# A change to a kernel

A Trainium2 kernel in raw Bass. Each change is traced through the code before it is run; then its result is given, and at the end why.

## The inputs

From the reference program:

~~~python
D_MODEL = 1024
BATCH = 1
SEQ = 256
DEPTH = 2
DA_HEADS = 4
DA_HEAD_DIM = 64
DA_WIDTH = DA_HEADS * 2 * DA_HEAD_DIM
CONV_CH = 512
CONV_WIDTH = 31
SB_HEADS = 8
SB_HEAD_DIM = 64
SB_WIDTH = SB_HEADS * SB_HEAD_DIM
N_BRANCH = 3
Q_BLOCK = 128
ROPE_THETA = 10000.0
MAX_POS_OFFSET = 1024
EPS = 1e-6
NEG_INF = -1e30
IN_SIZES = (DA_WIDTH, DA_WIDTH, DA_WIDTH, 2 * CONV_CH, SB_WIDTH, SB_WIDTH, SB_WIDTH, N_BRANCH * D_MODEL)
IN_COLS = sum(IN_SIZES)
IN_SPLITS = tuple(int(v) for v in np.cumsum(IN_SIZES)[:-1])
N_EXPERTS = 64
TOP_K = 8
N_GROUPS = 8
TOPK_GROUPS = 4
EXPERT_FF = 256
SHARED_FF = 256
ROUTED_SCALE = 2.5
EXPERT_BLOCK = 128
CTX_LEN = 256
GRID_W = 64
N_EVEN = (DEPTH + 1) // 2
N_ODD = DEPTH // 2
M_HEADS = 4
M_HEAD_DIM = D_MODEL // M_HEADS
M_WIDTH = M_HEADS * M_HEAD_DIM
M_CHUNK = 128
M_CONV = 3
P_WINDOWS = (2, 4, 8, 16)
P_GROUPS = len(P_WINDOWS)
P_GROUP_DIM = D_MODEL // P_GROUPS
P_WIDTH = P_GROUPS * P_GROUP_DIM
AB_WIDTH = M_WIDTH + P_WIDTH
def setup_inputs(seed=0):
    out = dict(first_inputs(seed))
    for name, value in second_inputs(seed + 1).items():
        if name != "x":
            out[name + "_2"] = value
    return out
def setup_inputs(seed=0):
    import zlib
    import numpy as np
    out = dict(_drawn_inputs(seed))
    spreads = {}
    factors = {'norm_mix_g': 4.078,
     'qn_g': 5.141,
     'kn_g': 6.735,
     'lam_q1': 4.167,
     'lam_k1': 6.063,
     'subln_g': 4.576,
     'b_dw': 5.315,
     'conv_ln_g': 6.273,
     'conv_ln_b': 8.0,
     'b_proj_b': 5.381,
     'g_pre_2': 3.778,
     'g_post_2': 7.163,
     'ab_mnorm_2': 22.421,
     'ab_pool_scale_2': 8.0,
     'c_sink_2': 64.0,
     'lam_q2': 2.858}
    for name, (base, spread) in spreads.items():
        noise = np.random.default_rng([zlib.crc32(name.encode()), seed]).standard_normal(out[name].shape)
        drawn = base * np.exp(spread * noise) if base else spread * noise
        out[name] = __import__('jax').numpy.asarray(drawn.astype(out[name].dtype))
    for name, factor in factors.items():
        out[name] = (out[name] * factor).astype(out[name].dtype)
    return out
~~~

## The kernel

This version passes the check below. Parts that the changes do not touch are left out, as marked.

~~~python
import math
from contextlib import ExitStack
import numpy as np
import concourse.bass as bass
# ... lines 5 to 10 stand in the diff
P = 128
D = 1024
# ... lines 13 to 16 left out
LAYERS = 2
EXPERTS = 64
# ... lines 19 to 24 stand in the diff
LAM_INIT = [0.8 - 0.6 * math.exp(-0.3 * l) for l in range(LAYERS)]
PAUSE = "pause"
CONST_COLS = {}
def make_consts():
    p = np.arange(P)
    cols = []
    at = [0]
    def add(name, a):
        a = np.asarray(a, np.float32).reshape(P, -1)
        CONST_COLS[name] = (at[0], a.shape[1])
        at[0] += a.shape[1]
        cols.append(a)
# ... lines 37 to 55 left out
    before = np.where(p[:, None] < p[None, :], 0.0, NEG)
    add("before", np.concatenate([before, np.zeros((P, P)), before], 1))
    add("tri_f", np.where(p[:, None] <= p[None, :], 0.0, NEG))
    add("tri_b", np.where(p[:, None] >= p[None, :], 0.0, NEG))
# ... lines 60 to 65 stand in the diff
    t = np.arange(256)
    band = []
# ... lines 68 to 83 left out
class Signal:
    def __init__(self, sem, name, table, ps):
        self.sem, self.name, self.table, self.ps, self.n = sem, name, table, ps, 0
    def __call__(self, *key, ps=None):
        self.n += 1
# ... lines 89 to 95 stand in the diff
        self.table[key] = (self.sem, self.n)
    def all(self):
        return self.sem, self.n
class Kit:
    def __init__(self, nc, ctx, I, consts, out):
        self.nc, self.ctx, self.I, self.consts, self.out = nc, ctx, I, consts, out
        self.te, self.ac, self.ve, self.gp, self.sp = nc.tensor, nc.scalar, nc.vector, nc.gpsimd, nc.sync
        self.ev, self.ps = {}, {}
        self.pe = Signal(self.sem("matmul_done"), "pe", self.ev, self.ps)
        self.act = Signal(self.sem("act_done"), "act", self.ev, self.ps)
        self.dve = Signal(self.sem("dve_done"), "dve", self.ev, self.ps)
        self.pool = Signal(self.sem("pool_done"), "pool", self.ev, self.ps)
# ... lines 108 to 113 stand in the diff
    def sem(self, name):
        return self.ctx.enter_context(self.nc.semaphore(name))
    def sb(self, name, shape):
        return self.ctx.enter_context(self.nc.sbuf_tensor(name, shape, F32))
    def bank(self, *until, only=None):
        if only is None:
            only = self.rot[self.turn % len(self.rot)]
            self.turn += 1
        for key in self.until[only]:
            sem, value = yield key
            if self.te_seen.get(sem.name, 0) < value:
                self.te.wait_ge(sem, value)
                self.te_seen[sem.name] = value
        self.until[only] = until
        return self.banks[only]
# ... lines 129 to 134 left out
        if self.over or (self.need is not None and self.need not in K.ev):
# ... lines 136 to 142 left out
def run(K, programs, lasting=()):
    programs = [Program(g) for g in programs]
    moved = True
    while moved:
        moved = False
        for p in (*programs, *lasting):
            moved = p.go(K) or moved
    stuck = [p.need for p in programs if not p.over]
    assert not stuck, (stuck, [p.need for p in lasting])
def step(stream):
    got = None
    while True:
        try:
            key = stream.send(got)
# ... lines 157 to 162 left out
    for _ in range(n):
        yield PAUSE
def meet(K, eng, own, name, wait=True):
    K.ev[("end", name, own.name)] = own.all()
    if wait:
        for other in ("pe", "act", "dve", "pool"):
            sem, value = yield ("end", name, other)
            if value > 0 and not (other == "pe" and own.name == "pe"):
                eng.wait_ge(sem, value)
def products(te, o, pairs, first=True, last=True, lax=False):
    for i, (l, r) in enumerate(pairs):
        ins = te.matmul(o, l, r, start=(first and i == 0), stop=(last and i == len(pairs) - 1), skip_group_check=lax)
    return ins
class Arena:
    def __init__(self, K, at=0):
        self.K, self.at = K, at
    def __call__(self, *shape):
        n = int(np.prod(shape))
        a = self.K.ar[:, self.at:self.at + n]
        self.at += n
        assert self.at <= AR_COLS, self.at
        if len(shape) == 2:
            a = a.rearrange("p (a b) -> p a b", a=shape[0])
        if len(shape) == 3:
            a = a.rearrange("p (a b c) -> p a b c", a=shape[0], b=shape[1])
        return a
def memory(K):
    nc, ctx = K.nc, K.ctx
    K.cst = K.sb("cst", [P, K.consts.shape[1]])
    K.ring_t = K.sb("ring", [P, UNITS * UNIT])
    K.xT = K.sb("xT", [P, 8, 512])
    K.hT = K.sb("hT", [P, 4096])
    K.par = K.sb("par", [P, 928])
    K.ar = K.sb("ar", [P, AR_COLS])
    K.banks = [ctx.enter_context(nc.psum_tensor(f"ps{i}", [P, 512], F32)) for i in range(8)]
    K.wdw = [K.sb(f"wdw{l}", [P, 124]) for l in range(LAYERS)]
    K.pmisc = K.sb("pmisc", [P, P])
    K.cosT, K.sinT = K.sb("cosT", [P, 256]), K.sb("sinT", [P, 256])
    K.landed = [K.sem(f"ring_landed{i}") for i in range(UNITS + 1)]
    K.s_more = [[K.sem(f"more_landed{l}{i}") for i in range(2)] for l in range(LAYERS)]
    K.more = [[Signal(K.sem(f"more_{n}{l}"), n, K.ev, K.ps) for n in ("pe", "act", "dve")] for l in range(LAYERS)]
    K.h = K.hT[:, 0:2048].rearrange("p (k t) -> p k t", k=8)
    K.merged = K.hT[:, 2048:4096].rearrange("p (k t) -> p k t", k=8)
    K.ident, K.ones = C(K, "ident"), C(K, "ones")
    at = [0]
# ... lines 208 to 212 left out
    K.craw = col(24).rearrange("p (c k) -> p c k", c=3)
    K.cact = col(24).rearrange("p (c k) -> p c k", c=3)
    K.bmod = [col(48).rearrange("p (j k) -> p j k", j=6) for _ in range(LAYERS)]
    K.bmod2 = [col(24).rearrange("p (j k) -> p j k", j=3) for _ in range(2)]
    K.gmix, K.gffn, K.bprb, K.gpre, K.gpost = [[col(8) for _ in range(2)] for _ in range(5)]
    K.brow = [col(64) for _ in range(LAYERS)]
    K.bgate, K.sink = col(4), col(16)
    K.mods = [col(48).rearrange("p (c j k) -> p c j k", c=1, j=6) for _ in range(LAYERS)]
    K.mods2 = [col(48).rearrange("p (c j k) -> p c j k", c=2, j=3) for _ in range(2)]
    K.neglam, K.sublnS = [[col(1) for _ in range(LAYERS)] for _ in range(2)]
    K.lams, K.lexp = col(4), col(4)
    K.amix, K.affn = [[col(8) for _ in range(LAYERS)] for _ in range(2)]
    K.sc2, K.gt2 = [[col(16).rearrange("p (s k) -> p s k", s=2) for _ in range(2)] for _ in range(2)]
    K.e_x, K.t_x = [[col(MORE) for _ in range(LAYERS)] for _ in range(2)]
    K.e_int = [col(MORE).bitcast(I32) for _ in range(LAYERS)]
    K.n_int = [col(1).bitcast(I32) for _ in range(LAYERS)]
def C(K, name):
    o, n = CONST_COLS[name]
    return K.cst[:, o:o + n]
def k_major(flat, n, k=8):
    return flat[:, 0:k * n].rearrange("p (k n) -> p k n", k=k)
def ring_plan(K):
    I = K.I
# ... lines 236 to 248 left out
    def down(l, e, w2):
# ... lines 250 to 293 left out
    K.loads = []
    for key, units, parts in K.items:
# ... lines 296 to 298 left out
        K.flat[key] = K.ring_t[:, pos * UNIT:(pos + units) * UNIT]
        K.loads.append((key, [x[2] for x in under], [(dst(K.flat[key]), src) for dst, src in parts]))
        pos += units
def sp_program(K):
    sp, landed = K.sp, K.landed
    counts = [0] * len(landed)
    for n, (key, under, parts) in enumerate(K.loads):
# ... lines 306 to 310 left out
        for dst, src in parts:
# ... lines 312 to 319 left out
    arena = Arena(K)
    K.rows, K.lamrow, K.posi = arena(3, P), arena(8, 64), arena(256)
    K.rt0 = arena(1024)
    K.posf, K.ang, K.rn, K.wrap = [arena(256) for _ in range(4)]
    K.xin = K.hT[:, 0:2048].rearrange("p (i d) -> p i d", i=2)
    K.cin = K.hT[:, 2048:4096].rearrange("p (i d) -> p i d", i=2)
    I = K.I
    K.misc, at = [], 0
    K.misc_rows = []
# ... lines 329 to 346 left out
    K.n_rows = at
    K.PM = {k: K.pmisc[:, o:o + n] for k, o, n in K.misc}
def act_params(K):
    ac, I = K.ac, K.I
    def by_feature(v):
        return v.rearrange("(p k) -> p k", k=8)
    def load(dst, src, slow=False):
        K.ac.dma_start(dst, src, allow_slow_non_contiguous=slow).then_inc(K.s_par, 16)
# ... lines 355 to 363 left out
        for dst, n in ((K.gmix, "norm_mix_g"), (K.gffn, "norm_ffn_g"), (K.bprb, "b_proj_b")):
# ... lines 365 to 370 left out
        for dst, n in ((K.gpre, "g_pre_2"), (K.gpost, "g_post_2")):
# ... lines 372 to 377 left out
    for dst, src in K.misc_rows:
        load(dst, src)
def pe_modulation(K, name, l, conds, parts, only=None):
    te, n = K.te, len(conds)
# ... lines 382 to 404 left out
    ac, rt = K.ac, K.rt[name, l]
# ... lines 406 to 416 left out
def dve_modulation(K, name, l, conds, parts, bias, dst, params=False):
    ve, n = K.ve, len(conds)
# ... lines 419 to 433 left out
    te = K.te
# ... lines 435 to 437 left out
    for _ in range(3):
# ... lines 439 to 459 left out
    ac = K.ac
# ... lines 461 to 463 left out
    for _ in range(3):
# ... lines 465 to 483 left out
    ve, own = K.ve, K.dve.all
    mod = dve_modulation(K, "mod", 0, [0], 6, K.bmod[0], K.mods[0], params=True)
    for _ in range(3):
# ... lines 487 to 532 left out
    ac = K.ac
    for k in range(0, 8, 2):
        for key in before(k):
# ... lines 536 to 540 left out
    ac.activation(r, r, ACT.Exp, scale=-0.5).then_inc(*K.act("rstd", tag))
# ... lines 542 to 552 left out
        ins = K.te.matmul(b[:, 0:n], K.ones, sq[:, k, :], start=(k == 0), stop=(k == 7))
    ins.then_inc(*K.pe("norm_sum", tag, ps=b))
def dve_norm(K, tag, c0, n, h, scale, r):
    ve = K.ve
# ... lines 557 to 564 left out
def layer_memory(K):
    arena = Arena(K)
    K.sq8, K.r1 = arena(8, 256), arena(256)
    arena = Arena(K)
    K.qR, K.kR = arena(4, 256), arena(4, 256)
    K.va, K.vc = arena(2, 512), arena(2, 512)
    K.hpad, K.acc = arena(4, 286), arena(4, 256)
    K.qc, K.kc = K.merged[:, 0:4, :], K.merged[:, 4:8, :]
    keep = arena.at
    K.q_raw, K.q_sq, K.q_t1, K.q_r = [[arena(2, 256) for _ in range(2)] for _ in range(4)]
    arena = Arena(K, keep)
    K.oa, K.oc = arena(4, 256), arena(4, 256)
    K.diff = [dict(s=arena(2, 256), a=arena(256), st=arena(8), at=arena(3, P), o=arena(256), r=arena(256))
              for _ in range(2)]
    K.stick_z, K.stick_e = [[arena(384) for _ in range(2)] for _ in range(2)]
    K.lnm, K.lnr = arena(256), arena(256)
    K.rt1 = arena(1024)
    K.ob = K.hpad[:, :, 0:256]
    K.rt = {("mod", 0): K.rt0, ("mod", 1): K.rt1, ("mod2", 0): K.rt1, ("mod2", 1): K.rt1}
    arena = Arena(K)
    K.f_y, K.sg = [arena(256) for _ in range(3)], arena(8, 256)
# ... lines 586 to 701 left out
def dve_projections(K, l):
# ... lines 703 to 719 left out
    for it in range(4):
        turned, pr = (K.qR, K.kR)[it // 2], it % 2
# ... lines 722 to 741 left out
def pool_projections(K, l):
    gp = K.gp
# ... lines 744 to 984 left out
def dve_branches(K, l):
    bias = (lambda name, q: K.bmod[q]) if l == 0 else (lambda name, q: K.bmod2[q])
    dst = (lambda name, q: K.mods[q]) if l == 0 else (lambda name, q: K.mods2[q])
    K.ve.wait_ge(*K.dve.all())
# ... lines 989 to 991 left out
def pe_merge(K, l):
# ... lines 993 to 995 left out
    for br, o in enumerate((K.oa, K.ob, K.oc)):
# ... lines 997 to 1005 left out
        for key in ready[br]:
            te.wait_ge(*(yield key))
# ... lines 1008 to 1059 left out
def pool_merge(K, l):
    K.ev["end", ("branches", l), "pool"] = K.pool.all()
    yield from ()
def moe_memory(K):
# ... lines 1064 to 1083 stand in the diff
        at[0] += n
        return room[:, at[0] - n:at[0]]
# ... lines 1086 to 1090 left out
def pe_moe_start(K, l):
# ... lines 1092 to 1122 left out
    products(te, b[0:64, 128:129], [(K.rep[:, i, :], K.ones[:, 0:1])
                                    for i in range(2)]).then_inc(*K.pe("ranks", l, ps=b))
# ... lines 1125 to 1137 stand in the diff
    ac = K.ac
    yield from act_norm(K, ("ffn", l), 256, 256, K.h, [K.mods[l][:, 0, 3, :]], K.sq8, K.r1,
# ... lines 1140 to 1146 left out
    for i in range(2):
        for q in range(2):
            ac.wait_ge(*(yield ("h_turned", l, i, q)))
            ac.activation(K.hx[:, i, q * 512:(q + 1) * 512], K.ps["h_turned", l, i, q][:, :],
                          ACT.Copy).then_inc(*K.act("hx", l, i, q))
def dve_moe_start(K, l):
    ve, own = K.ve, K.dve.all
    yield from dve_norm(K, ("ffn", l), 256, 256, K.h, [K.affn[l]], K.r1)
    sc, bi, mk, posm, rep = K.sc, K.bi, K.mk, K.posm, K.rep
    s8, gs, rank, cmp1, cmp2, top8, den = K.s8, K.gs8, K.rank, K.cmp1, K.cmp2, K.top8, K.den
    ve.wait_ge(*own())
    ve.wait_ge(*(yield ("scores", l)))
    ve.tensor_tensor(bi, sc, K.brow[l].unsqueeze(1).to_broadcast([P, 2, 64]), ALU.add).then_inc(*K.dve())
# ... lines 1160 to 1163 left out
    ve.tensor_tensor(gs.rearrange("p i g -> p (i g)"), s8[:, :, 0], s8[:, :, 1], ALU.add).then_inc(*K.dve())
    tri8 = C(K, "tri8").rearrange("p (a b) -> p a b", a=8)
    for i in range(2):
# ... lines 1167 to 1172 left out
        ve.tensor_tensor(cmp2[:, i], gb, ga, ALU.is_equal).then_inc(*K.dve())
# ... lines 1174 to 1178 left out
        ve.tensor_reduce(rank[:, i, :], cmp1[:, i], AX, ALU.add).then_inc(*K.dve())
        ve.wait_ge(*own())
        ve.tensor_scalar(gs[:, i, :], rank[:, i, :], 3.5, None, ALU.is_lt).then_inc(*K.dve())
        ve.wait_ge(*own())
        ve.tensor_tensor(mv, bv, ga, ALU.mult).then_inc(*K.dve())
        ve.tensor_scalar(rank[:, i, :], gs[:, i, :], 1.0, 1.0e30, ALU.subtract, ALU.mult).then_inc(*K.dve())
        ve.wait_ge(*own())
        ve.tensor_tensor(mv, mv, rank[:, i, :].unsqueeze(2).to_broadcast([P, 8, 8]), ALU.add).then_inc(*K.dve())
        ve.wait_ge(*own())
        ve.max(top8[:, i, :], mk[:, i, :]).then_inc(*K.dve())
        ve.wait_ge(*own())
        ve.match_replace(rep[:, i, :], top8[:, i, :], mk[:, i, :], -3.0e38).then_inc(*K.dve())
        ve.wait_ge(*own())
        ve.tensor_tensor(rep[:, i, :], mk[:, i, :], rep[:, i, :], ALU.not_equal).then_inc(*K.dve())
    ve.wait_ge(*own())
    ve.tensor_tensor(mk, rep, sc, ALU.mult).then_inc(*K.dve())
    ve.wait_ge(*own())
    ve.tensor_reduce(den, mk, AX, ALU.add).then_inc(*K.dve())
    ve.wait_ge(*own())
    ve.tensor_scalar(den, den, 1e-20, None, ALU.add).then_inc(*K.dve())
    ve.wait_ge(*own())
    ve.reciprocal(den, den).then_inc(*K.dve())
# ... lines 1201 to 1206 stand in the diff
                         ALU.mult).then_inc(*K.dve("shared_g", l, j))
    ve.tensor_tensor(K.below, K.ones, C(K, "from_s"), ALU.subtract).then_inc(*K.dve("chosen", l))
    ve.wait_ge(*(yield ("ranks", l)))
    ps = K.ps["ranks", l]
    ve.scalar_tensor_tensor(posm, ps[:, 0:128].rearrange("p (i e) -> p i e", i=2), 1.0, rep, ALU.add,
                            ALU.mult).then_inc(*K.dve())
    ve.wait_ge(*own())
# ... lines 1214 to 1229 stand in the diff
    b = yield from K.bank(("g", l, p))
    for q in range(2):
# ... lines 1232 to 1240 left out
    for kk in range(8):
        for u in range(2):
            ins = te.matmul(b[BOTH[u], :], K.x_b[:, kk, BOTH[u]], w[u][:, :, kk, :], start=(kk == 0), stop=(kk == 7))
    ins.then_inc(*K.pe("up", l, p, ps=b))
    for u in range(2):
# ... lines 1246 to 1259 stand in the diff
    for u in range(2):
        if p < PAIRS:
            te.wait_ge(*(yield ("ring", "down", l, 2 * p + u)))
            w.append(k_major(K.flat["down", l, 2 * p + u], D, 2))
        else:
            w.append(k_major(K.wbuf[u][1], D, 2))
    for q in range(2):
# ... lines 1267 to 1269 left out
        for j in range(2):
            for u in range(2):
                ins = te.matmul(b[BOTH[u], :], K.t_b[:, j * P + u * SLOTS:j * P + (u + 1) * SLOTS],
                                w[u][:, j, q * 512:(q + 1) * 512], start=(j == 0), stop=(j == 1))
        ins.then_inc(*K.pe("down", l, p, q, ps=b))
    for u in range(2):
# ... lines 1276 to 1287 stand in the diff
    b = yield from K.bank(("listed_sums", l), only=4)
    te.wait_ge(*(yield ("list_nb", l)))
    by_e = K.nb[0:64, 0:1].to_broadcast([64, P])
    products(te, b[:, 0:64], [(by_e, K.below[0:64, 0:64])])
# ... lines 1292 to 1298 stand in the diff
            yield from pe_scatter(K, l, p - 1)
        yield from pe_turn(K, l, p)
# ... lines 1301 to 1307 stand in the diff
    K.until = [(("res", l, 7),) for _ in range(8)]
def act_experts(K, l):
    ac = K.ac
    def gathered(p):
        ac.wait_ge(*(yield ("x_ps", l, p, 0)))
        if p > 0:
            ac.wait_ge(*(yield ("up", l, p - 1)))
        ac.activation(K.x_b[:, 0:4, :], K.ps["x_ps", l, p, 0][:, :].rearrange("p (k s) -> p k s", k=4),
                      ACT.Copy).then_inc(*K.act("x", l, p, 0))
    yield from gathered(0)
    for p in range(PAIRS + 1):
# ... lines 1319 to 1321 left out
        ac.activation(K.u_b, K.ps["up", l, p][:, 0:256], ACT.Silu).then_inc(*K.act("silu", l, p))
        if p < PAIRS:
            yield from gathered(p + 1)
        ac.wait_ge(*(yield ("down", l, p, 0)))
        if p > 0:
# ... lines 1327 to 1369 stand in the diff
    e_x, t_x = K.e_x[l], K.t_x[l]
# ... lines 1371 to 1376 left out
    ve.tensor_tensor(K.upto[0:64, :], K.below[0:64, 0:64], K.ident[0:64, 0:64], ALU.add).then_inc(*K.dve("list_nb", l))
# ... lines 1378 to 1381 left out
    ve.tensor_tensor(nrow, se[:, 1, :], se[:, 0, :], ALU.subtract).then_inc(*K.dve())
    ve.tensor_copy(K.n_int[l], se[:, 1, 63:64]).then_inc(*K.dve())
    ve.tensor_scalar(none, iota[:, 0:MORE], se[:, 1, 63:64], 1.0e6, ALU.is_ge, ALU.mult).then_inc(*K.dve())
    yield PAUSE
    ve.tensor_tensor(over, se[:, 1, :].unsqueeze(1).to_broadcast([P, MORE, 64]),
                     iota[:, 0:MORE].unsqueeze(2).to_broadcast([P, MORE, 64]), ALU.is_le).then_inc(*K.dve())
    yield PAUSE
    ve.wait_ge(*own())
    ve.tensor_reduce(e_x, over, AX, ALU.add).then_inc(*K.dve())
    yield PAUSE
    ve.wait_ge(*own())
    ve.tensor_tensor(over, over, nrow.unsqueeze(1).to_broadcast([P, MORE, 64]), ALU.mult).then_inc(*K.dve())
    yield PAUSE
    ve.wait_ge(*own())
    ve.tensor_reduce(t_x, over, AX, ALU.add).then_inc(*K.dve())
    ve.wait_ge(*own())
    ve.tensor_tensor(t_x, iota[:, 0:MORE], t_x, ALU.subtract).then_inc(*K.dve())
    ve.wait_ge(*own())
    ve.tensor_scalar(t_x, t_x, 1.0, float(SLOTS), ALU.add, ALU.mult).then_inc(*K.dve())
    ve.wait_ge(*own())
    ve.tensor_tensor(t_x, t_x, none, ALU.add).then_inc(*K.dve())
    ve.tensor_scalar(e_x, e_x, float(EXPERTS - 1), None, ALU.min).then_inc(*K.dve())
    ve.wait_ge(*own())
    ve.tensor_copy(K.e_int[l], e_x).then_inc(*K.dve("listed", l))
    ve.wait_ge(*own())
    yield PAUSE
def dve_experts(K, l):
    ve = K.ve
    def gathered(p):
        ve.wait_ge(*(yield ("x_ps", l, p, 1)))
        if p > 0:
# ... lines 1413 to 1420 stand in the diff
        ve.wait_ge(*(yield ("silu", l, p)))
# ... lines 1422 to 1439 stand in the diff
    a, b = K.wbuf[x % 2]
    for dst, n, k in ((a[:, 0, :], "w1", 8), (a[:, 1, :], "w3", 8), (b, "w2", 2)):
        src = K.I[n][l][bass.ds(e, 1), :, :].rearrange("a (p k) f -> p (a k f)", k=k)
        sp.dma_start(dst, src).then_inc(K.s_more[l][x % 2], 16)
# ... lines 1444 to 1448 left out
def more_blocks(K, l):
    for sig in (K.pe, K.act, K.dve):
        K.sp.wait_ge(*sig.all())
    total = K.nc.values_load(K.n_int[l][0:1, 0:1], min_val=0, max_val=MORE)
# ... lines 1453 to 1459 stand in the diff
                    if eng is not K.te or sig is not pe:
                        eng.wait_ge(*sig.all())
# ... lines 1462 to 1465 left out
    chain(1)
# ... lines 1467 to 1487 stand in the diff
        te.wait_ge(*landed[q])
    for kk in range(8):
        for u in range(2):
            w13 = K.wbuf[u][0].rearrange("p m (k f) -> p m k f", k=8)
            ins = te.matmul(g1[BOTH[u], :], K.x_b[:, kk, BOTH[u]], w13[:, :, kk, :], start=(kk == 0), stop=(kk == 7))
# ... lines 1493 to 1501 stand in the diff
        for j in range(2):
            for u in range(2):
                w2 = k_major(K.wbuf[u][1], D, 2)
                ins = te.matmul(bank[BOTH[u], :], K.t_b[:, j * P + u * SLOTS:j * P + (u + 1) * SLOTS],
                                w2[:, j, q * 512:(q + 1) * 512], start=(j == 0), stop=(j == 1))
# ... lines 1507 to 1515 stand in the diff
    g0, g1, o0, o1 = K.banks[4:8]
    ac.wait_ge(*(yield ("b_x_ps", l, x, 0)))
    ac.activation(K.x_b[:, 0:4, :], g0[:, :].rearrange("p (k s) -> p k s", k=4), ACT.Copy).then_inc(*act("b_x", l, x, 0))
    ac.wait_ge(*(yield ("b_up", l, x)))
    ac.activation(K.u_b, g1[:, 0:256], ACT.Silu).then_inc(*act("b_silu", l, x))
    ac.wait_ge(*(yield ("b_down", l, x, 0)))
    ac.activation(K.o_b[:, 0:512], o0[:, :], ACT.Copy).then_inc(*act("b_o", l, x, 0))
# ... lines 1523 to 1545 stand in the diff
    K.sq8b, K.r1b = arena(8, 512), arena(512)
    arena = Arena(K)
# ... lines 1548 to 1556 left out
    keep = arena.at
# ... lines 1558 to 1581 left out
def dve_scales2(K, l):
# ... lines 1583 to 1586 left out
    K.ve.wait_ge(*K.dve.all())
# ... lines 1588 to 1611 left out
def act_scan(K):
# ... lines 1613 to 1615 left out
    ac.activation(K.g16[0:16, :], K.ps["g16_ps",][0:16, :], ACT.Copy).then_inc(*K.act("g16"))
# ... lines 1617 to 1622 left out
    for d in range(2):
        if d == 1:
            ac.wait_ge(*(yield ("scan_turned", 0)))
        ac.wait_ge(*K.act.all())
        ac.activation(e, K.gates[0:4, 2 * d + 1, :], ACT.Abs).then_inc(*K.act())
        ac.wait_ge(*K.act.all())
        ac.activation(e, e, ACT.Exp, scale=-1.0).then_inc(*K.act())
        yield PAUSE
        ac.wait_ge(*K.act.all())
# ... lines 1632 to 2006 left out
def pool_heads(K):
    gp = K.gp
# ... lines 2009 to 2011 left out
def pe_project_norm(K, tag, n, pairs, sq):
# ... lines 2013 to 2016 left out
    for k in range(8):
        b = yield from K.bank(("pn_y", tag, k))
        products(te, b[:, 0:n], pairs(k)).then_inc(*K.pe("pn_ps", tag, k, ps=b))
        if k > 0:
            te.wait_ge(*(yield ("pn_sq", tag, k - 1)))
            te.matmul(tot[:, 0:n], K.ones, sq[(k - 1) % 2], start=(k == 1), stop=False,
                      skip_group_check=True).then_inc(*K.pe("pn_add", tag, k - 1))
    te.wait_ge(*(yield ("pn_sq", tag, 7)))
    te.matmul(tot[:, 0:n], K.ones, sq[1], start=False, stop=True,
              skip_group_check=True).then_inc(*K.pe("pn_add", tag, 7, ps=tot))
# ... lines 2027 to 2073 left out
def pe_attention_start(K):
    te, h = K.te, K.h2
    hx = h[:, :, 256:512]
# ... lines 2077 to 2144 left out
def pe_gate_z(K):
    te, hx = K.te, K.h2[:, :, 256:512]
# ... lines 2147 to 2215 left out
def dve_head(K, chs, own_bank, gates):
# ... lines 2217 to 2219 left out
    for n, ch in enumerate(chs):
        for u in range(2):
# ... lines 2222 to 2232 left out
            ve.tensor_reduce(st[:, 0, :], s, AX, ALU.max).then_inc(*K.dve())
# ... lines 2234 to 2281 left out
def dve_attention(K):
# ... lines 2283 to 2285 left out
    for i in range(2):
        for k0 in (0, 4):
            ve.wait_ge(*(yield ("out_turned", i, k0)))
            dst = K.xo[:, i, :].rearrange("p (d k) -> p k d", k=8)[:, k0:k0 + 4, :]
# ... lines 2290 to 2317 left out
    yield from meet(K, K.ve, K.dve, ("experts", l))
def pool_layer(K, l):
# ... lines 2320 to 2325 stand in the diff
    yield from pe_heads(K)
    yield from pe_about(K)
# ... lines 2328 to 2347 left out
def build(nc, I, consts, out):
    with ExitStack() as ctx:
# ... lines 2350 to 2357 left out
        loads = Program(sp_program(K))
        run(K, [pe_start(K), act_start(K), dve_start(K)], [loads])
# ... lines 2360 to 2366 stand in the diff
w_proj_a w_dw b_dw conv_ln_g conv_ln_b w_proj_b b_proj_b w_proj_c w_out w_router b_router w1 w3 w2 ws1 ws3 ws2
# ... lines 2368 to 2385 left out
~~~

## The check

Each version is built for the chip and then run in the instruction-level simulator with its race detector on. The run must end, and the outputs must be finite and agree with the reference within bounds. A version can fail by a data race, a semaphore race, a deadlock, NaN or inf, wrong values, a read of memory that it has not written, or a refusal by the build. The simulator fills memory that was never written with NaN and refuses most reads of bytes that still belong to an earlier tile. The race detector takes semaphore waits and drains, with what follows from them, as order. Queue order serves between TensorE's matmuls and transposes, except in the row-tile case below; on another engine it does not order a compute instruction's write after an earlier compute instruction's read, whatever the distance. It also counts as data races, when nothing orders them, two engines on one PSUM bank and 32-partition quadrant, reads included; two matmuls from different row tiles of one tiling mode into one bank and quadrant; and two Pool instructions in which different Q7 cores both read or both write the same 16 partitions, the cores being counted from each operand's start partition. A wait on an engine's compute instruction covers its earlier compute instructions. Most reads of SBUF or PSUM bytes last written under another tensor's name are refused, padding included.

## Change 1, to the kernel above

~~~diff
--- before.py
+++ after.py
@@ -5,6 +5,7 @@
 from concourse import mybir
 F32 = mybir.dt.float32
 I32 = mybir.dt.int32
+U32 = mybir.dt.uint32
 ALU = mybir.AluOpType
 ACT = mybir.ActivationFunctionType
 AX = mybir.AxisListType.X
@@ -19,6 +20,7 @@
 PAIRS = EXPERTS // 2
 SLOTS = 64
 MORE = 32
+NO_TOKEN = 4096.0
 LN_EXP = "natural_log_exp_and_others"
 AR_COLS = 15976
 BOTH = (slice(0, SLOTS), slice(SLOTS, P))
@@ -60,6 +62,8 @@
     inv = (np.float32(10000.0) ** (-np.arange(0, 64, 2, dtype=np.float32) / np.float32(64))).astype(np.float32)
     add("inv", inv[p % 32][:, None])
     add("iota", np.broadcast_to(np.arange(64)[None, :], (P, 64)))
+    add("token", p[:, None] + np.array([[0.0, P]]) - NO_TOKEN)
+    add("token_row", np.broadcast_to((np.arange(256) - NO_TOKEN)[None, :], (P, 256)))
     add("eps", np.full((P, 1), EPS))
     a8 = np.arange(8)
     add("tri8", np.broadcast_to((a8[None, :] < a8[:, None]).astype(np.float32).reshape(1, 64), (P, 64)))
@@ -89,7 +93,8 @@
         if key:
             assert key not in self.table, key
             self.table[key] = (self.sem, self.n)
-            self.ps[key] = ps
+            if ps is not None:
+                self.ps[key] = ps
         return self.sem, 1
     def also(self, *key):
         assert key not in self.table, key
@@ -108,6 +113,7 @@
         self.s_c, self.s_x = self.sem("cond_landed"), self.sem("x_landed")
         self.s_par, self.s_out = self.sem("params_landed"), self.sem("out_written")
         self.n_par = 0
+        self.n_gather = [0, 0]
         self.until = [() for _ in range(8)]
         self.rot, self.turn, self.te_seen = list(range(8)), 0, {}
         self.items, self.flat = [], {}
@@ -1064,20 +1070,28 @@
     arena = Arena(K)
     K.mk, K.posm = arena(2, 64), arena(2, 64)
     K.count, K.below = arena(1), arena(P)
+    K.tok_w = arena(2, 64, 2)
+    K.slot, K.slot_row = arena(PAIRS + 1, 2), arena(PAIRS + 1).bitcast(U32)
     keep = arena.at
     K.sc, K.bi, K.rep = arena(2, 64), arena(2, 64), arena(2, 64)
     K.s8, K.gs8, K.rank = arena(16, 8), arena(2, 8), arena(2, 8)
     K.cmp1, K.cmp2 = arena(2, 8, 8), arena(2, 8, 8)
     K.top8, K.den = arena(2, 8), arena(2)
+    arena = Arena(K, keep + 1024)
+    K.f_s, K.wT = [arena(2, P) for _ in range(2)], [arena(256) for _ in range(2)]
+    K.u_b, K.g_b, K.o_b, K.t_b = arena(256), arena(256), arena(1024), arena(256)
+    K.more_one, K.more_at, K.more_tok_w = arena(2, 64), arena(2, 2), arena(2, 2, 2)
+    K.more_pick = arena(2, 2, 2 * 64)
+    K.wbuf = [[arena(2, 2048), arena(2048)], [arena(2, 2048), K.hT[:, 0:2048]]]
     arena = Arena(K, keep)
-    K.f_s, K.f_w = [arena(2, P) for _ in range(2)], [arena(2, P) for _ in range(2)]
-    K.x_b, K.u_b, K.g_b, K.o_b, K.t_b = arena(8, P), arena(256), arena(256), arena(1024), arena(512)
-    K.more_one, K.more_at = arena(2, 64), None
-    K.more_pick = arena(2, 2, 2 * 64)
-    K.more_at = arena(2, 4)
-    K.wbuf = [[arena(2, 2048), arena(2048)], [arena(2, 2048), K.hT[:, 0:2048]]]
+    K.x_b = arena(8, P)
     K.gs, K.ss = [K.ar[:, n:n + 512].rearrange("p (j t) -> p j t", j=2) for n in (AR_COLS - 1024, AR_COLS - 512)]
     K.hx = K.hT[:, 2048:4096].rearrange("p (i d) -> p i d", i=2)
+    K.x_g = [K.hT[:, 2048:3072], K.hT[:, 3072:4096]]
+    K.y_s = K.hT[:, 0:2048].rearrange("p (i d) -> p i d", i=2)
+    K.hx_rows = K.nc.dram_tensor("hx_rows", (256, D), F32).ap()
+    K.s_hx, K.s_gather = K.sem("hx_rows_kept"), [K.sem(f"gathered{i}") for i in range(2)]
+    K.s_beyond = [K.sem(f"beyond_gathered{l}") for l in range(LAYERS)]
     room = K.wbuf[0][0].rearrange("p a n -> p (a n)")
     at = [0]
     def take(n):
@@ -1125,13 +1139,12 @@
     w2 = k_major(K.flat["down", l, EXPERTS], D, 2)
     te.wait_ge(*(yield ("ring", "down", l, EXPERTS)))
     te.wait_ge(*(yield ("shared_g", l, 1)))
-    for k in range(8):
-        if k % 2 == 0:
-            yb = yield from K.bank(only=k // 2)
-        o = yb[:, (k % 2) * 256:(k % 2) * 256 + 256]
+    for n in range(4):
+        i, q = divmod(n, 2)
+        yb = yield from K.bank(only=n)
         for j in range(2):
-            ins = te.matmul(o, w2[:, j, k::8], K.gs[:, j, :], start=(j == 0 and k % 2 == 0), stop=False,
-                            skip_group_check=True)
+            ins = te.matmul(yb[:, :], K.gs[:, j, i * P:(i + 1) * P], w2[:, j, q * 512:(q + 1) * 512], start=(j == 0),
+                            stop=False, skip_group_check=True)
     ins.then_inc(*K.pe("shared_down", l))
     K.pe.also("used", "down", l, EXPERTS)
 def act_moe_start(K, l):
@@ -1201,6 +1214,9 @@
     ve.wait_ge(*own())
     for i in range(2):
         ve.tensor_scalar(mk[:, i, :], mk[:, i, :], den[:, i:i + 1], 2.5, ALU.mult, ALU.mult).then_inc(*K.dve())
+        ve.tensor_copy(K.tok_w[:, i, :, 0], C(K, "token")[:, i:i + 1].to_broadcast([P, 64])).then_inc(*K.dve())
+    ve.wait_ge(*own())
+    ve.tensor_copy(K.tok_w[:, :, :, 1], mk).then_inc(*K.dve())
     for j in range(2):
         ve.wait_ge(*(yield ("shared_silu", l, j)))
         ve.tensor_tensor(K.gs[:, j, :], K.ss[:, j, :], K.ps["shared_up", l, j][:, 256:512],
@@ -1214,16 +1230,24 @@
     ve.tensor_scalar(posm, posm, -1.0, None, ALU.add).then_inc(*K.dve("places", l))
     ve.tensor_copy(K.count[0:64, :], ps[0:64, 128:129]).then_inc(*K.dve("count", l))
     ve.wait_ge(*own())
-def pe_gather(K, l, p):
+def pe_slots(K, l, p, b, at):
     te, s = K.te, K.f_s[p % 2]
+    te.wait_ge(*(yield ("select", l, p)))
+    for u in range(2):
+        for i in range(2):
+            r = K.tok_w[:, i, 2 * p + u, :] if p < PAIRS else K.more_tok_w[:, u, i, :]
+            ins = te.matmul(b[BOTH[u], at:at + 2], s[:, i, BOTH[u]], r, start=(i == 0), stop=(i == 1))
+    K.ps["slot_ps", l, p] = b[:, at:at + 2]
+    return ins
+def pe_gathered(K, l, p):
+    te = K.te
     for q in range(2):
         b = yield from K.bank(("x", l, p, q))
         if q == 0:
-            te.wait_ge(*(yield ("select", l, p)))
+            te.wait_ge(*(yield ("gathered", l, p)))
         for k in range(4):
             c = (4 * q + k) * P
-            for i in range(2):
-                ins = te.matmul(b[:, k * P:(k + 1) * P], K.hx[:, i, c:c + P], s[:, i, :], start=(i == 0), stop=(i == 1))
+            ins = te.transpose(b[:, k * P:(k + 1) * P], K.x_g[p % 2][:, c:c + P], K.ident)
         ins.then_inc(*K.pe("x_ps", l, p, q, ps=b))
 def pe_up(K, l, p):
     te = K.te
@@ -1246,14 +1270,16 @@
         if p < PAIRS:
             K.pe.also("used", "up", l, 2 * p + u)
 def pe_turn(K, l, p):
-    te, w = K.te, K.f_w[p % 2]
-    b = yield from K.bank(("t", l, p))
+    te = K.te
+    b = yield from K.bank(*([("t", l, p), ("slot", l, p + 2)] if p + 2 <= PAIRS else [("t", l, p)]))
+    if p + 2 <= PAIRS:
+        yield from pe_slots(K, l, p + 2, b, 256)
     te.wait_ge(*(yield ("g", l, p)))
     for j in range(2):
-        te.transpose(b[:, j * P:(j + 1) * P], K.g_b[:, j::2], K.ident)
-    for i in range(2):
-        ins = te.transpose(b[:, 256 + i * P:256 + (i + 1) * P], w[:, i, :], K.ident)
+        ins = te.transpose(b[:, j * P:(j + 1) * P], K.g_b[:, j::2], K.ident)
     ins.then_inc(*K.pe("turned", l, p, ps=b))
+    if p + 2 <= PAIRS:
+        K.pe.also("slot_ps", l, p + 2)
 def pe_down(K, l, p):
     te = K.te
     w = []
@@ -1276,12 +1302,13 @@
         if p < PAIRS:
             K.pe.also("used", "down", l, 2 * p + u)
 def pe_scatter(K, l, p):
-    te, yb = K.te, K.banks[0:4]
+    te = K.te
+    te.wait_ge(*(yield ("w_turned", l, p)))
     for q in range(2):
         te.wait_ge(*(yield ("o", l, p, q)))
-    for k in range(8):
-        ins = te.matmul(yb[k // 2][:, (k % 2) * 256:(k % 2) * 256 + 256], K.o_b[:, k::8], K.t_b[:, 256:512], start=False,
-                        stop=False, skip_group_check=True)
+        for i in range(2):
+            ins = te.matmul(K.banks[2 * i + q][:, :], K.wT[p % 2][:, i * P:(i + 1) * P], K.o_b[:, q * 512:(q + 1) * 512],
+                            start=False, stop=False, skip_group_check=True)
     ins.then_inc(*K.pe("scattered", l, p))
 def pe_listing(K, l):
     te = K.te
@@ -1292,7 +1319,12 @@
     products(te, b[:, 64:128], [(by_e, K.upto[0:64, :])]).then_inc(*K.pe("list_sums", l, ps=b))
 def pe_experts(K, l):
     K.rot, K.turn = [4, 5, 6, 7], 0
-    yield from pe_gather(K, l, 0)
+    b = yield from K.bank(("slot", l, 0), ("slot", l, 1))
+    for p in range(2):
+        ins = yield from pe_slots(K, l, p, b, 2 * p)
+    ins.then_inc(*K.pe("slot_ps", l, 0))
+    K.pe.also("slot_ps", l, 1)
+    yield from pe_gathered(K, l, 0)
     for p in range(PAIRS + 1):
         yield from pe_up(K, l, p)
         if p > 0:
@@ -1301,7 +1333,7 @@
         if p == 4:
             yield from pe_listing(K, l)
         if p < PAIRS:
-            yield from pe_gather(K, l, p + 1)
+            yield from pe_gathered(K, l, p + 1)
         yield from pe_down(K, l, p)
     yield from pe_scatter(K, l, PAIRS)
     K.rot, K.turn = list(range(8)), 0
@@ -1327,43 +1359,49 @@
             ac.wait_ge(*(yield ("scattered", l, p - 1)))
         ac.activation(K.o_b[:, 0:512], K.ps["down", l, p, 0][:, :], ACT.Copy).then_inc(*K.act("o", l, p, 0))
 def dve_select(K, l, p):
-    ve, s, w = K.ve, K.f_s[p % 2], K.f_w[p % 2]
+    ve, s = K.ve, K.f_s[p % 2]
     iota = C(K, "iota")
     if p >= 2:
-        ve.wait_ge(*(yield ("x_ps", l, p - 2, 1)))
-        ve.wait_ge(*(yield ("turned", l, p - 2)))
+        ve.wait_ge(*(yield ("slot_ps", l, p - 2)))
     if p == PAIRS:
-        choose(K, K.dve, (K.posm, K.mk, K.e_x[l], K.t_x[l]), 0, s, w, K.more_one,
-               K.more_pick.rearrange("p b a (i e) -> p b a i e", i=2), K.more_at)
-        K.dve.also("select", l, p)
-        return
-    for u in range(2):
-        e = 2 * p + u
-        for i in range(2):
-            at = K.posm[:, i, e:e + 1]
-            ins = ve.tensor_scalar(s[:, i, BOTH[u]], iota, at, None, ALU.is_equal).then_inc(*K.dve())
-            ve.tensor_scalar(w[:, i, BOTH[u]], iota, at, K.mk[:, i, e:e + 1], ALU.is_equal,
-                             ALU.mult).then_inc(*K.dve())
+        choose(K, K.dve, (K.posm, K.mk, K.e_x[l], K.t_x[l]), 0, s)
+    else:
+        for u in range(2):
+            for i in range(2):
+                ve.tensor_scalar(s[:, i, BOTH[u]], iota, K.posm[:, i, 2 * p + u:2 * p + u + 1], None,
+                                 ALU.is_equal).then_inc(*K.dve())
     K.dve.also("select", l, p)
-def choose(K, dve, lists, x0, s, w, one, pick, at):
+def slot_rows(K, dve, p, ps):
+    K.ve.tensor_copy(K.slot[:, p, :], ps).then_inc(*dve())
+    return K.ve.tensor_scalar(K.slot_row[:, p:p + 1], ps[:, 0:1], NO_TOKEN, None, ALU.add).then_inc(*dve())
+def dve_slots(K, l, p):
+    K.ve.wait_ge(*(yield ("slot_ps", l, p)))
+    slot_rows(K, K.dve, p, K.ps["slot_ps", l, p])
+    K.dve.also("slot", l, p)
+def weights_turned(K, dve, p, w):
+    K.ve.wait_ge(*dve.all())
+    K.ve.tensor_scalar(w, C(K, "token_row"), K.slot[:, p, 0:1], K.slot[:, p, 1:2], ALU.is_equal, ALU.mult).then_inc(*dve())
+def choose(K, dve, lists, x0, s):
     ve, iota = K.ve, C(K, "iota")
+    one, at = K.more_one, K.more_at
+    pick = K.more_pick.rearrange("p b a (i e) -> p b a i e", i=2)
     posm, mk, e_x, t_x = lists
     for b in range(2):
         x, n = x0 + b, slice(b * SLOTS, (b + 1) * SLOTS)
         ve.tensor_scalar(one[:, b], iota, e_x[:, x:x + 1], None, ALU.is_equal).then_inc(*dve())
+        ve.tensor_copy(K.more_tok_w[:, b, :, 0], C(K, "token")).then_inc(*dve())
         for a, src in enumerate((posm, mk)):
             ve.wait_ge(*dve.all())
             ve.tensor_tensor(pick[:, b, a], src, one[:, b].unsqueeze(1).to_broadcast([P, 2, 64]),
                              ALU.mult).then_inc(*dve())
             ve.wait_ge(*dve.all())
-            ve.tensor_reduce(at[:, b, 2 * a:2 * a + 2], pick[:, b, a], AX, ALU.add).then_inc(*dve())
+            dst = at[:, b, :] if a == 0 else K.more_tok_w[:, b, :, 1]
+            ve.tensor_reduce(dst, pick[:, b, a], AX, ALU.add).then_inc(*dve())
         ve.wait_ge(*dve.all())
-        ve.tensor_scalar(at[:, b, 0:2], at[:, b, 0:2], t_x[:, x:x + 1], None, ALU.subtract).then_inc(*dve())
+        ve.tensor_scalar(at[:, b, :], at[:, b, :], t_x[:, x:x + 1], None, ALU.subtract).then_inc(*dve())
         ve.wait_ge(*dve.all())
         for i in range(2):
             ve.tensor_scalar(s[:, i, n], iota, at[:, b, i:i + 1], None, ALU.is_equal).then_inc(*dve())
-            ve.tensor_scalar(w[:, i, n], iota, at[:, b, i:i + 1], at[:, b, 2 + i:3 + i], ALU.is_equal,
-                             ALU.mult).then_inc(*dve())
 def dve_listing(K, l):
     ve, own, iota = K.ve, K.dve.all, C(K, "iota")
     nb, t1, se, none, nrow, over = K.nb, K.t1, K.se, K.none, K.nrow, K.over
@@ -1413,8 +1451,11 @@
             ve.wait_ge(*(yield ("up", l, p - 1)))
         ve.tensor_copy(K.x_b[:, 4:8, :], K.ps["x_ps", l, p, 1][:, :].rearrange("p (k s) -> p k s",
                                                                                k=4)).then_inc(*K.dve("x", l, p, 1))
-    ve.wait_ge(*(yield ("hx", l, 1, 1)))
-    yield from dve_select(K, l, 0)
+    for p in range(2):
+        yield from dve_select(K, l, p)
+    for p in range(2):
+        yield from dve_slots(K, l, p)
+    yield from dve_select(K, l, 2)
     yield from gathered(0)
     listing = dve_listing(K, l)
     for p in range(PAIRS + 1):
@@ -1422,18 +1463,43 @@
         if p > 0:
             ve.wait_ge(*(yield ("turned", l, p - 1)))
         ve.tensor_tensor(K.g_b, K.u_b, K.ps["up", l, p][:, 256:512], ALU.mult).then_inc(*K.dve("g", l, p))
-        if p < PAIRS:
-            yield from dve_select(K, l, p + 1)
+        if p >= 2:
+            ve.wait_ge(*(yield ("scattered", l, p - 2)))
+        weights_turned(K, K.dve, p, K.wT[p % 2])
+        K.dve.also("w_turned", l, p)
         ve.wait_ge(*(yield ("turned", l, p)))
         if p > 0:
-            ve.wait_ge(*(yield ("scattered", l, p - 1)))
-        ve.tensor_copy(K.t_b, K.ps["turned", l, p][:, :]).then_inc(*K.dve("t", l, p))
+            ve.wait_ge(*(yield ("down", l, p - 1, 1)))
+        ve.tensor_copy(K.t_b, K.ps["turned", l, p][:, 0:256]).then_inc(*K.dve("t", l, p))
+        if p + 2 <= PAIRS:
+            yield from dve_slots(K, l, p + 2)
         if 4 <= p < 10:
             yield from step(listing)
+        if p + 3 <= PAIRS:
+            yield from dve_select(K, l, p + 3)
         if p < PAIRS:
             yield from gathered(p + 1)
         ve.wait_ge(*(yield ("down", l, p, 1)))
+        if p > 0:
+            ve.wait_ge(*(yield ("scattered", l, p - 1)))
         ve.tensor_copy(K.o_b[:, 512:1024], K.ps["down", l, p, 1][:, :]).then_inc(*K.dve("o", l, p, 1))
+def pool_experts(K, l):
+    gp = K.gp
+    for i in range(2):
+        for q in range(2):
+            gp.wait_ge(*(yield ("hx", l, i, q)))
+    gp.dma_start(K.hx_rows.rearrange("(i p) d -> p i d", i=2), K.hx).then_inc(K.s_hx, 16)
+    gp.wait_ge(K.s_hx, 16 * (l + 1))
+    for p in range(PAIRS + 1):
+        gp.wait_ge(*(yield ("slot", l, p)))
+        if p >= 2:
+            gp.wait_ge(*(yield ("x_ps", l, p - 2, 1)))
+        fetch_rows(K, p, K.x_g[p % 2]).then_inc(K.s_gather[p % 2], 16)
+        K.n_gather[p % 2] += 16
+        K.ev["gathered", l, p] = (K.s_gather[p % 2], K.n_gather[p % 2])
+def fetch_rows(K, p, dst):
+    return K.gp.indirect_dma_start(dst, None, K.hx_rows, bass.IndirectOffsetOnAxis(ap=K.slot_row[:, p:p + 1], axis=0),
+                                   bounds_check=255, oob_is_err=False)
 def sp_load_more(K, l, x):
     sp, e_int = K.sp, K.e_int[l]
     e = sp.value_load(e_int[0:1, x:x + 1], min_val=0, max_val=EXPERTS - 1)
@@ -1453,7 +1519,7 @@
     def chain(q):
         with K.nc.If(total > 2 * q):
             landed = [sp_load_more(K, l, x) for x in (2 * q, 2 * q + 1)]
-            run(K, [pe_beyond(K, l, 2 * q, landed), act_beyond(K, l, 2 * q), dve_beyond(K, l, 2 * q)])
+            run(K, [pe_beyond(K, l, 2 * q, landed), act_beyond(K, l, 2 * q), dve_beyond(K, l, 2 * q), pool_beyond(K, l, 2 * q)])
             pe, act, dve = K.more[l]
             for eng, own in ((K.te, None), (K.ac, act), (K.ve, dve), (K.gp, None), (K.sp, None)):
                 for sig in (pe, act, dve):
@@ -1467,21 +1533,20 @@
     for eng in (K.te, K.ac, K.ve, K.gp, K.sp):
         for x in range(2):
             eng.wait_ge(*K.ev["more_w", l, x])
-def beyond_tiles(K):
-    pick = K.o_b[:, 0:512].rearrange("p (b a i e) -> p b a i e", b=2, a=2, i=2)
-    one = K.f_s[1].rearrange("p i n -> p (i n)")[:, 0:P].rearrange("p (b n) -> p b n", b=2)
-    at = K.f_w[1][:, 0, 0:8].rearrange("p (b n) -> p b n", b=2)
-    return K.f_s[0], K.f_w[0], one, pick, at
 def pe_beyond(K, l, x, landed):
-    te, pe = K.te, K.more[l][0]
-    s, w = beyond_tiles(K)[0:2]
+    te, pe, s = K.te, K.more[l][0], K.f_s[0]
     g0, g1, o0, o1 = K.banks[4:8]
     te.wait_ge(*(yield ("b_select", l, x)))
+    for u in range(2):
+        for i in range(2):
+            ins = te.matmul(g0[BOTH[u], 0:2], s[:, i, BOTH[u]], K.more_tok_w[:, u, i, :], start=(i == 0), stop=(i == 1))
+    ins.then_inc(*pe("b_slot_ps", l, x))
+    te.wait_ge(*(yield ("b_slot", l, x)))
+    te.wait_ge(*(yield ("b_gathered", l, x)))
     for q, b in enumerate((g0, o0)):
         for k in range(4):
             c = (4 * q + k) * P
-            for i in range(2):
-                ins = te.matmul(b[:, k * P:(k + 1) * P], K.hx[:, i, c:c + P], s[:, i, :], start=(i == 0), stop=(i == 1))
+            ins = te.transpose(b[:, k * P:(k + 1) * P], K.x_g[0][:, c:c + P], K.ident)
         ins.then_inc(*pe("b_x_ps", l, x, q))
     for q in range(2):
         te.wait_ge(*(yield ("b_x", l, x, q)))
@@ -1493,9 +1558,7 @@
     ins.then_inc(*pe("b_up", l, x))
     te.wait_ge(*(yield ("b_g", l, x)))
     for j in range(2):
-        te.transpose(g0[:, j * P:(j + 1) * P], K.g_b[:, j::2], K.ident)
-    for i in range(2):
-        ins = te.transpose(g0[:, 256 + i * P:256 + (i + 1) * P], w[:, i, :], K.ident)
+        ins = te.transpose(g0[:, j * P:(j + 1) * P], K.g_b[:, j::2], K.ident)
     ins.then_inc(*pe("b_turned", l, x))
     te.wait_ge(*(yield ("b_t", l, x)))
     for q, bank in enumerate((o0, o1)):
@@ -1507,9 +1570,9 @@
         ins.then_inc(*pe("b_down", l, x, q))
     for q in range(2):
         te.wait_ge(*(yield ("b_o", l, x, q)))
-    for k in range(8):
-        ins = te.matmul(K.banks[k // 2][:, (k % 2) * 256:(k % 2) * 256 + 256], K.o_b[:, k::8], K.t_b[:, 256:512],
-                        start=False, stop=False, skip_group_check=True)
+        for i in range(2):
+            ins = te.matmul(K.banks[2 * i + q][:, :], K.wT[0][:, i * P:(i + 1) * P], K.o_b[:, q * 512:(q + 1) * 512],
+                            start=False, stop=False, skip_group_check=True)
     ins.then_inc(*pe("b_scattered", l, x))
 def act_beyond(K, l, x):
     ac, act = K.ac, K.more[l][1]
@@ -1523,23 +1586,44 @@
 def dve_beyond(K, l, x):
     ve, dve = K.ve, K.more[l][2]
     g0, g1, o0, o1 = K.banks[4:8]
-    s, w, one, pick, at = beyond_tiles(K)
-    choose(K, dve, (K.posm, K.mk, K.e_x[l], K.t_x[l]), x, s, w, one, pick, at)
+    choose(K, dve, (K.posm, K.mk, K.e_x[l], K.t_x[l]), x, K.f_s[0])
     dve.also("b_select", l, x)
+    ve.wait_ge(*(yield ("b_slot_ps", l, x)))
+    slot_rows(K, dve, PAIRS, g0[:, 0:2])
+    dve.also("b_slot", l, x)
+    weights_turned(K, dve, PAIRS, K.wT[0])
     ve.wait_ge(*(yield ("b_x_ps", l, x, 1)))
     ve.tensor_copy(K.x_b[:, 4:8, :], o0[:, :].rearrange("p (k s) -> p k s", k=4)).then_inc(*dve("b_x", l, x, 1))
     ve.wait_ge(*(yield ("b_silu", l, x)))
     ve.tensor_tensor(K.g_b, K.u_b, g1[:, 256:512], ALU.mult).then_inc(*dve("b_g", l, x))
     ve.wait_ge(*(yield ("b_turned", l, x)))
-    ve.tensor_copy(K.t_b, g0[:, :]).then_inc(*dve("b_t", l, x))
+    ve.tensor_copy(K.t_b, g0[:, 0:256]).then_inc(*dve("b_t", l, x))
     ve.wait_ge(*(yield ("b_down", l, x, 1)))
     ve.tensor_copy(K.o_b[:, 512:1024], o1[:, :]).then_inc(*dve("b_o", l, x, 1))
-def dve_residual(K, l):
+def pool_beyond(K, l, x):
+    K.gp.wait_ge(*(yield ("b_slot", l, x)))
+    fetch_rows(K, PAIRS, K.x_g[0]).then_inc(K.s_beyond[l], 16)
+    K.ev["b_gathered", l, x] = (K.s_beyond[l], 8 * x)
+def act_sum(K, l):
+    for i in range(2):
+        K.ac.activation(K.y_s[:, i, 0:512], K.banks[2 * i][:, :], ACT.Copy).then_inc(*K.act("y", l, i, 0))
+    yield from ()
+def pe_sum(K, l):
     for k in range(8):
-        o = K.banks[k // 2][:, (k % 2) * 256:(k % 2) * 256 + 256]
-        x = K.xT[:, k, 256:512]
+        b = K.banks[4 + k // 2]
+        for i in range(2):
+            if k == 0:
+                for q in range(2):
+                    K.te.wait_ge(*(yield ("y", l, i, q)))
+            ins = K.te.transpose(b[:, (k % 2) * 256 + i * P:(k % 2) * 256 + (i + 1) * P], K.y_s[:, i, k::8], K.ident)
+        ins.then_inc(*K.pe("y_turned", l, k))
+def dve_sum(K, l):
+    for i in range(2):
+        K.ve.tensor_copy(K.y_s[:, i, 512:1024], K.banks[2 * i + 1][:, :]).then_inc(*K.dve("y", l, i, 1))
+    for k in range(8):
+        K.ve.wait_ge(*(yield ("y_turned", l, k)))
+        o, x = K.banks[4 + k // 2][:, (k % 2) * 256:(k % 2) * 256 + 256], K.xT[:, k, 256:512]
         K.ve.scalar_tensor_tensor(x, o, K.mods[l][:, 0, 5, k:k + 1], x, ALU.mult, ALU.add).then_inc(*K.dve("res", l, k))
-    yield from ()
 def second_memory(K):
     K.h2 = K.hT[:, :].rearrange("p (k t) -> p k t", k=8)
     arena = Arena(K)
@@ -2320,6 +2404,7 @@
     yield from meet(K, K.gp, K.pool, ("before", l), wait=l == 0)
     yield from pool_projections(K, l)
     yield from pool_merge(K, l)
+    yield from pool_experts(K, l)
     yield from meet(K, K.gp, K.pool, ("experts", l))
 def pe_second(K):
     yield from pe_pools(K)
@@ -2360,7 +2445,7 @@
         for l in range(LAYERS):
             run(K, [pe_layer(K, l), act_layer(K, l), dve_layer(K, l), pool_layer(K, l)], [loads])
             more_blocks(K, l)
-            run(K, [dve_residual(K, l)])
+            run(K, [pe_sum(K, l), act_sum(K, l), dve_sum(K, l)])
         run(K, [pe_second(K), act_second(K), dve_second(K), pool_second(K)], [loads])
         assert loads.over, loads.need
 _INS = """x c positions w_mod b_mod norm_mix_g norm_ffn_g w_in qn_g kn_g lam_q1 lam_k1 lam_q2 lam_k2 subln_g
~~~

### Trace

1. Hunks in order.
 - Constants: `U32`, `NO_TOKEN`, and "token" [P,2] and "token_row" [P,256] in `cst`. `Signal` keeps `ps` only when given. `n_gather` is added.
 - `moe_memory`: adds `tok_w`, `slot`, `slot_row`, `wT`, `more_tok_w`, `x_g`, `y_s`, DRAM `hx_rows` and semaphores; moves `f_s`, `u_b`, `wbuf`; `f_w` goes.
 - `pe_moe_start`: shared down product now writes token-major into banks 0-3.
 - `dve_moe_start`: fills `tok_w`.
 - `pe_slots` and `pe_gathered` replace `pe_gather`; `pe_turn` carries slots at columns 256:258; `pe_scatter` uses `wT`.
 - DVE: `dve_select`, `slot_rows`, `weights_turned`, `choose` and the `dve_experts` order change.
 - Pool: `pool_experts`, `fetch_rows`, `pool_beyond`.
 - Beyond programs follow the same scheme; `beyond_tiles` goes.
 - `dve_residual` becomes `pe_sum`, `act_sum`, `dve_sum`, using banks 0-3 as source and 4-7 as destination. `build` runs them.

2. Space in `ar`. Head: 128+128+1+128+256+66+33 = 740, so `keep` is 740. The second arena starts at 1764: `f_s` 512 and `wT` 512 reach 2788; 256+256+1024+256 reach 4580; 128+4+8+512 reach 5232; `wbuf` adds 4096+2048+4096 and reaches 15472 columns. The limit is 15976, a gap of 504 columns or 2016 bytes. The routing scratch from 740 takes 384+128+16+16+256+16+2 = 818, below the 1024 gap, so `f_s` misses it. `x_b` at 740 covers that scratch, but `gathered(0)` follows "slot", which follows the DVE's selection and so the end of routing. This fits.

3. Is the slot product sound? `pe_slots` multiplies a one-hot `s` by `tok_w`, holding token-4096 and weight. An empty slot gives 0 and 0. `slot_row` then becomes 4096, above `bounds_check=255`, and `oob_is_err=False` skips it, so `x_g` keeps earlier bytes. Those are `hx` or earlier gathers, finite and written under `hT`. `weights_turned` compares 0 with values in -4096..-3841, finds no match, and gives weight 0. Empty slots contribute nothing.

4. Does the gather overwrite `hx` too early? `pool_experts` waits for all four "hx" events, stores `K.hx`, then `gp.wait_ge(K.s_hx, 16 * (l + 1))` holds until the full count, 16 then 32. The Trainium skill's DMA page says the full increment means that all data landed. For p=0 and 1 nothing else reads `x_g`. For p=2, `("x_ps", l, 0, 1)` frees `x_g[0]`. At p=32, `("x_ps", l, 30, 1)` does. Each parity has its own semaphore, and its next gather follows PE's use of the previous one. Closed.

5. Loop order. PE emits up p, scatter p-1, turn p, gathered p+1, down p. Turn p emits slots p+2, which need "select" p+2. DVE makes selects 0, 1 and 2 before the loop and select p+3 in trip p. At p=0, select 3 waits `slot_ps` 1, signalled before the loop. At p=15, select 18 waits `slot_ps` 16, emitted in turn 14. At p=29, select 32 runs `choose`, after the listing stepped in trips 4 to 9. Gathered p+1 needs "slot" p+1, made in trip p-1. No cycle appears.

6. Reuse in the loop. `wT[p % 2]` waits "scattered" p-2. `t_b` waits "down" p-1, 1. The upper half of `o_b` waits "scattered" p-1. The turn's bank holds slots and transposes, and its `until` lists both "t" and "slot". DVE reads only after the last transpose of that bank, since `also("slot_ps", ...)` follows the increment. In the first slot bank both pairs finish before `ins.then_inc`. These hold.

7. Beyond blocks. `pool_beyond` records `8 * x`; `chain(1)` gives x=2, hence 16, and the next gives 32, matching one 16 per nested block. PE waits "b_slot" before transposing into g0, so DVE's read of g0 precedes that write. The first suspicion, a zero wait value at x=0, closes because `chain(1)` is the first call.

8. The sums at the end. ACT reads banks 0 and 2, DVE reads banks 1 and 3, so they keep to different banks. PE waits "y" for all four parts at k=0. The destination is `b = K.banks[4 + k // 2]`, columns `(k % 2) * 256` onward.
 - k=0: two transposes into bank 4, columns 0:256, then the increment ("y_turned", l, 0).
 - k=1: two transposes into bank 4, columns 256:512. The only `wait_ge` in `pe_sum` is under `if k == 0`, so nothing holds this.
 - k=6 and k=7 share bank 7 likewise.

9. Can DVE read bank 4 while k=1 is being written? `dve_sum` issues `K.ve.wait_ge(*(yield ("y_turned", l, k)))`. The key for k=0 holds the PE count just after k=0; each k raises the count by one. At that count DVE starts `scalar_tensor_tensor` with `o` in bank 4, columns 0:256, all 128 partitions. PE's k=1 writes cover all 128 partitions of bank 4. PE has no wait on "res" 0, and DVE's wait does not cover k=1. The Trainium skill's PSUM page makes any two engines on one bank and 32-partition quadrant at once a collision, at disjoint columns too. Could `bank()` guard it? `pe_sum` takes `K.banks` directly, so no `until` is consulted. The pair is unordered in both directions, four times per layer.

10. Weighing. The gather, slot and weight paths close on their waits, and the arena fits. The pair in step 9 is unordered by any printed line, and `build` runs these three programs unconditionally for every layer, so a detector that goes by order should meet it in layer 0. The values themselves look right. The forecast is a PSUM bank conflict between `pe_sum` at odd k and `dve_sum` at the preceding even k.

Verdict before the run: it fails with a data race (chance of passing: 4 in 100).

### Result

The version failed with a data race.

~~~text
PsumBankConflict: PSUM bank conflict (core 0): DVE READ(ps4) and the earlier PE WRITE(ps4) both use PSUM bank 4, partitions 0-31, and nothing orders them: the earlier instruction is PE instruction #2516 and engine DVE is only synchronized with PE instructions through #2514.
Prior Instruction I-9097 :  PE Matmult out=[dt.float32@ps4_set+384:[[512, 128], [1, 128]]] in=[dt.float32@cst_set:[[4612, 128], [1, 128]], dt.float32@hT_set+1025:[[4096, 128], [8, 128]]] start_tensor_calc=True stop_tensor_calc=True is_transpose=True tile_size=(128, 128) tile_position=(0, 0)  update:S[matmul_done]++1
Current Instruction I-9111 : DVE TensorScalarPtr wait:S[matmul_done]>=430 out=[dt.float32@xT_set+256:[[4096, 128], [1, 256]]] in=[dt.float32@ps4_set:[[512, 128], [1, 256]], dt.float32@par_set+460:[[928, 128], [1, 1]], dt.float32@xT_set+256:[[4096, 128], [1, 256]]] op0=AluOpType.mult reverse0=False op1=AluOpType.add reverse1=False apply_transpose=False is_tensor_scalar_addr=False is_scalar_tensor_tensor=True is_tensor_tensor_scan=False negate_second_output=False  update:S[dve_done]++1
~~~

## Trying a fix

Steps 8 and 9 found it. `hT_set+1025` written to `ps4_set+384` is the i=1, k=1 transpose, PE #2516. DVE's k=0 sum reads `ps4_set` after `matmul_done>=430`, covering PE only through #2514. Each read must wait for its bank's odd k.

~~~diff
--- before.py
+++ after.py
@@ -1622,5 +1622,5 @@
         K.ve.tensor_copy(K.y_s[:, i, 512:1024], K.banks[2 * i + 1][:, :]).then_inc(*K.dve("y", l, i, 1))
     for k in range(8):
-        K.ve.wait_ge(*(yield ("y_turned", l, k)))
+        K.ve.wait_ge(*(yield ("y_turned", l, k | 1)))
         o, x = K.banks[4 + k // 2][:, (k % 2) * 256:(k % 2) * 256 + 256], K.xT[:, k, 256:512]
         K.ve.scalar_tensor_tensor(x, o, K.mods[l][:, 0, 5, k:k + 1], x, ALU.mult, ALU.add).then_inc(*K.dve("res", l, k))
~~~

With `k | 1`, both sums on a bank follow all four of its transposes, and PE moves on to another bank, so banks 4 to 7 all close. PE waits only for "y", so no cycle arises, and no count or space changes. Later bank users wait for ("res", l, 7), which follows every such read. The remaining risk is a fault hidden in layer 1 or the second part; layer 0 already ran as far as these sums. Chance of passing: 87 in 100.

The patched version passed the check.

The patched version passed, which confirms that waiting for `k | 1` removes the conflict; it was not run on a chip. The patch cures the fault: each DVE sum now follows all four transposes into its bank. It gives up the overlap of an even sum with the odd transposes of its own bank, which was the fault itself. The rest of the change stays. The try's "must" is too strong: PE's odd transposes could instead have waited for the even sum on their bank. Its sentence on later bank users is printed only for those that go through `bank()`; whether left-out lines take `K.banks` directly is not shown.

## Why change 1 failed

The deciding rule, stated by the check and by the Trainium skill's PSUM page, is that two engines may not be unordered on one bank and quadrant; the page adds that disjoint columns still collide.

A chip would be harmed where the accesses overlap: the PSUM page gives `PSUM_COLLISION`, with status 1004 and wrong read data (not run). The old `dve_residual` read banks 0-3 with no PE program beside it.

The trace in hindsight. The forecast before the run was right: step 9 decided it, with step 8 supplying the bank layout, and both hold. Step 7's "one 16 per nested block" leans on left-out lines of `chain`. Step 10's layer 0 agrees with the message: its scalar at `par_set+460` is `K.mods[0][:, 0, 5, 0:1]`, since the printed `col` calls from `K.craw` on put `K.mods[0]` at 420. The failing run does not by itself settle steps 2 to 7, but the patched version keeps that code and passed, so those doubts about space, gather, loop order and reuse close as far as its run goes.

To carry over. When one engine works on a PSUM bank in several parts and another engine starts on a part at its own semaphore count, check each access of the first engine to that bank and 32-partition quadrant. It must either be covered by that count or otherwise be ordered before or after the other engine's access, even if the columns are disjoint.
